# A change to a kernel

A Trainium2 kernel in raw Bass. Each change is traced through the code before it is run; then its result is given, and at the end why.

## The inputs

From the reference program:

~~~python
D_MODEL = 1024
BATCH = 1
SEQ = 256
DEPTH = 2
EPS = 1e-5
HEAD_DIM = 64
SSD_HEADS = 8
SSD_WIDTH = SSD_HEADS * HEAD_DIM
SSD_GROUPS = 2
SSD_STATE = 128
SSD_CHUNK = 128
CONV_K = 4
XBC_WIDTH = SSD_WIDTH + 2 * SSD_GROUPS * SSD_STATE
MOBA_HEADS = 4
MOBA_WIDTH = MOBA_HEADS * HEAD_DIM
MOBA_BLOCK = 256
MOBA_TOPK = 3
MOBA_QBLOCK = 64
SWA_HEADS = 4
SWA_KV_HEADS = 2
SWA_WIDTH = SWA_HEADS * HEAD_DIM
SWA_KV_WIDTH = SWA_KV_HEADS * HEAD_DIM
SWA_WINDOW = 128
SWA_BLOCK = 128
MIX_WIDTH = SSD_WIDTH + MOBA_WIDTH + SWA_WIDTH
N_IN = SSD_WIDTH + XBC_WIDTH + SSD_HEADS + 3 * MOBA_WIDTH + SWA_WIDTH + 2 * SWA_KV_WIDTH
PEER_HEADS = 8
PEER_TOPK = 16
PEER_NKEYS = 128
PEER_EXPERTS = PEER_NKEYS * PEER_NKEYS
PEER_DKEY = 256
PEER_HALF = PEER_DKEY // 2
PEER_CHUNK = 128
NSA_HEADS = 8
NSA_HEAD_DIM = 64
NSA_KV_HEADS = 2
NSA_GROUP = NSA_HEADS // NSA_KV_HEADS
NSA_WIDTH = NSA_HEADS * NSA_HEAD_DIM
KV_WIDTH = NSA_KV_HEADS * NSA_HEAD_DIM
CMP_LEN = 32
CMP_STRIDE = 16
def setup_inputs(seed=0):
    out = dict(first_inputs(seed))
    for name, value in second_inputs(seed + 1).items():
        if name != "x":
            out[name + "_2"] = value
    return out
def setup_inputs(seed=0):
    import zlib
    import numpy as np
    out = dict(_drawn_inputs(seed))
    spreads = {}
    factors = {'norm2_g': 2.884,
     'conv_b': 4.935,
     'ssd_norm_g': 3.953,
     'moba_norm_g': 4.514,
     'swa_sinks': 3.444,
     'swa_norm_g': 4.372,
     'ffn1_pre_g_2': 2.911,
     'ffn1_post_g_2': 3.714,
     'nsa_out_g_2': 3.427,
     'ret_gn_g_2': 6.096,
     'mix_post_g_2': 3.098,
     'xa_pre_g_2': 3.483,
     'xa_post_g_2': 3.343,
     'ffn2_pre_g_2': 5.3,
     'ffn2_post_g_2': 7.359}
    for name, (base, spread) in spreads.items():
        noise = np.random.default_rng([zlib.crc32(name.encode()), seed]).standard_normal(out[name].shape)
        drawn = base * np.exp(spread * noise) if base else spread * noise
        out[name] = __import__('jax').numpy.asarray(drawn.astype(out[name].dtype))
    for name, factor in factors.items():
        out[name] = (out[name] * factor).astype(out[name].dtype)
    return out
~~~

## The kernel

This version passes the check below. Parts that the changes do not touch are left out, as marked.

~~~python
from contextlib import ExitStack
import concourse.bass as bass
import numpy as np
from concourse import mybir
F32 = mybir.dt.float32
F32R = mybir.dt.float32r
BF16 = mybir.dt.bfloat16
U32 = mybir.dt.uint32
ALU = mybir.AluOpType
ACT = mybir.ActivationFunctionType
AX = mybir.AxisListType
P = 128
DEPTH = 2
D = 1024
T = 256
TT = T // P
KC = D // P
NBLK = 512
TILE = KC * NBLK
RING = 4
ADA_DVE = 6
PART = TILE // 2
NEG = -1e30
LOWEST = -3.0e38
HD = 64
# ... lines 26 to 39 left out
D_FF = 2816
FC = D_FF // P
NSA_H, NSA_G = 8, 2
NCMP = (T - 32) // 16 + 1
JP = 16
# ... lines 45 to 62 left out
        self.next = 0
        self.fills = {}
        self.tiles = {}
        self.parts = {}
        self.last_part = {}
    def fill(self, name, n, bank=None, times=1, parts=0, of=None, last=None, start=0):
        for i in range(start, start + n):
            b = self.next if bank is None else bank + i
            if bank is None:
                self.next = (b + 1) % 8
            self.fills[name, i] = (b, self.count[b], self.fill_count[b])
            self.count[b] += times
            if last:
                self.last_part[name, i] = name, last[i]
            elif parts:
                self.last_part[name, i] = of or name, i if parts == 1 else i // 2 * parts + parts - 1
            else:
                self.fill_count[b] += times
# ... lines 81 to 86 left out
def plan_first(before=None):
# ... lines 88 to 138 left out
def plan_second(before):
    p = Plan([c + b for c, b in zip(before.count, before.bank_base)], 0)
    p.fill_base = [c + b for c, b in zip(before.fill_count, before.fill_base)]
    for f in ("f1", "f2"):
        if f == "f2":
# ... lines 144 to 166 left out
            p.fill("oT", 4)
            p.fill("nout", 4, last=(2, 2, 3, 3))
            p.fill("xk", 4, parts=1)
            p.fill("xv", 4, parts=2)
            p.fill("xT", 4)
            p.fill("xq", 4, parts=1)
            p.fill("xS", XH)
            p.fill("xPT", XH)
            p.fill("xO", XH)
# ... lines 176 to 183 stand in the diff
    assert len(p.parts) % 4 == 0
    return p
# ... lines 186 to 197 left out
class At:
    def __init__(self, plan, l, banks_filled, banks_emptied, tiles_landed, tiles_used, ps, ring, part):
        self.plan, self.l, self.part = plan, l, part
        self.bf, self.be, self.tl, self.tu = banks_filled, banks_emptied, tiles_landed, tiles_used
        self.ps, self.ring = ps, ring
    def bank(self, name, i=0):
        return self.ps[:, self.plan.fills[name, i][0], :]
# ... lines 205 to 207 left out
    def free(self, name, i=0, it=0):
        b, n = self._use(name, i, it)
        return self.be[b], n + 1
    def filled(self, name, i=0, it=0):
        if (name, i) in self.plan.last_part:
            return self.part(self.plan, self.l, *self.plan.last_part[name, i]).done()
        b, _, n = self.plan.fills[name, i]
        return self.bf[b], self.l * self.plan.fill_count[b] + it + (self.plan.fill_base[b] + n + 1)
    def emptied(self, name, i=0, it=0):
        b, n = self._use(name, i, it)
        return self.be[b], n + 2
    def fill_sem(self, name, i=0):
        return self.bf[self.plan.fills[name, i][0]]
    def empty_sem(self, name, i=0):
        return self.be[self.plan.fills[name, i][0]]
# ... lines 223 to 241 left out
class Part:
# ... lines 243 to 251 left out
        return self.sems["upper_used"], self._count(0)
    def upper_copied(self):
        return self.sems["lower_ready"], self._count(RAW - SPLIT)
    def upper(self):
        return self.sems["upper_ready"], self._count(0)
    def lower_free(self):
        return self.sems["parts_done"], self._count(0)
    def lower(self):
        return self.sems["lower_ready"], self._count(RAW)
    def done(self):
        return self.sems["parts_done"], self._count(SPLIT)
# ... lines 263 to 268 left out
def two_mixers_and_peer_then_nsa_retention_memory(nc, a, out, gates_dram, mem_dram, ada_dram):
# ... lines 270 to 273 left out
    with ctx:
# ... lines 275 to 280 left out
        work_at = -(-nc.sbuf_base // 32) * 32
        work = sb("work", 16384)
        scr_at = -(-nc.sbuf_base // 32) * 32
        scr = sb("scr", 6144)
# ... lines 285 to 290 left out
        hT_at = -(-nc.sbuf_base // 32) * 32
# ... lines 292 to 303 left out
        upper_ready, upper_used = sem("upper_ready"), sem("upper_used")
        lower_ready, parts_done = sem("lower_ready"), sem("parts_done")
# ... lines 306 to 312 left out
        def S(name):
            if name not in signals:
                signals[name] = sem(name)
            return signals[name]
        def expert_part(l, it, n):
            return Part(it + (firsts[l].turn_base + firsts[l].turns - TURNS), n, piece_sems)
        def part(plan, l, name, i, after=0):
            return Part(l * plan.turns + plan.turn_base, plan.parts[name, i] + after, piece_sems)
# ... lines 321 to 330 left out
        def view(buf, at_, n, pat=None, **kw):
            v = buf[:, at_:at_ + n]
            return v.rearrange(pat, **kw) if pat else v
# ... lines 334 to 375 left out
        ada_row = [scr[0:1, c:c + NBLK // 2] for c in (512, 5888)]
        def ada_sub(s):
            return view(work, 14336 + NBLK * (s % 4), NBLK)
        gates_in = view(scr, 768, 4096, "p (b g i t) -> p b g i t", b=2, g=16, i=8)
        gact = [view(b, at_ + 1024 * j, 1024, "p (u c t) -> p u c t", u=2, c=2)
                for b, at_, n in ((mod, 2048, 3), (rowp, 0, 3), (work, 0, 14)) for j in range(n)]
        def parts_at(name, shape, at_):
            return nc.alloc_sbuf_tensor_at(name, shape, F32R, offset=at_)
        raw = ring[:, 0:2, :].rearrange("p s (r n) -> p (s r) n", r=2)
        upper = parts_at("weights_upper", [P, 2, PART], ring_at + 4 * 2 * TILE)
        lower = parts_at("weights_lower", [P, 2, PART], ring_at + 4 * 3 * TILE)
        hT_up = parts_at("hT_upper", [P, KC, T], hT_at)
        hT1 = hT_up, parts_at("hT1_lower", [P, KC, T], mod_at)
# ... lines 389 to 394 stand in the diff
               parts_at("positions_lower", [P, 2, JP, 30], work_at + 4 * 8688))
# ... lines 396 to 401 stand in the diff
        qr = view(work, 3072, 1024, "p (c t) -> p c t", c=4)
        kr = view(work, 4096, 1024, "p (c t) -> p c t", c=4)
        vr = view(work, 5120, 1024, "p (a n) -> p a n", a=TT)
# ... lines 405 to 407 left out
        sel = [view(b, at_ + 384 * j, 384) for b, at_, n in
               ((work, 10800, 3), (work, 1024, 2), (scr, 3072, 2), (work, 14336, 1)) for j in range(n)]
        ro = view(work, 3072, 1024, "p (a n) -> p a n", a=TT)
        Zsum = view(scr, 2048, 960, "p (s j n) -> p s j n", s=2, j=JP)
        retm = view(work, 14832, RH * 384, "p (h n) -> p h n", h=RH)
        memnT = view(scr, 0, 2048, "p (c t) -> p c t", c=KC)
# ... lines 414 to 452 left out
                sp.sem_inc(S("held"), 1)
# ... lines 454 to 456 left out
            sp.sem_inc(S("held"), 1)
# ... lines 458 to 520 left out
        def _(g):
# ... lines 522 to 532 left out
            for l in range(DEPTH):
                g.wait_ge(*part(firsts[l], 0, "wq", 7).lower())
                for n in range(2 * CHOOSE + SPLIT):
                    p_ = expert_part(l, 0, n)
# ... lines 537 to 541 left out
        def _(pe):
            mm = nc.tensor.matmul
# ... lines 544 to 552 left out
                    pe.sem_inc(S("held"), 1)
# ... lines 554 to 562 left out
            def scaled_transposes(k, name, value, busy=0):
                if busy:
                    keep_busy(k, name, busy)
                for t in range(TT):
                    pe.wait_ge(S("diag"), value + (t + 1))
                    pe.sem_inc(S("held"), 1)
                    for i in range(4):
                        if t == 0:
                            pe.wait_ge(*k.free(name, i))
                        for e in range(2):
                            c = 2 * i + e
                            m = mm(k.bank(name, i)[:, (2 * e + t) * P:(2 * e + t + 1) * P],
                                   x[:, t, c * P:(c + 1) * P], diag[:, t, :], start=True, stop=True,
                                   skip_group_check=True)
                        if t == TT - 1:
                            m.then_inc(k.fill_sem(name, i), 1)
            def wait_for_half(fresh, half, c):
                k, name, signal, value, *turned = fresh
                if half == 0:
                    pe.wait_ge(S(signal), value + ((c // 2 + 2) % 4 if turned else c // 2) + 1)
                else:
                    pe.wait_ge(*k.emptied(name, c // 2))
            def halves_of(p_, c):
                return (w[:, p_.r % SPLIT, :].rearrange("p (c n) -> p c n", c=c) for w in (upper, lower))
            def by_feature(p_, bank, src, fresh=None):
                up, lo = halves_of(p_, KC)
                pe.wait_ge(*p_.upper())
                for e in range(2):
                    for n in range(2):
                        for c in range(KC):
                            if fresh and e == 0 and c % 2 == 0:
                                wait_for_half(fresh, n, c)
                            s_ = src[n] if fresh else src[1 - n]
                            m = mm(bank[:, e * T:(e + 1) * T], up[:, c, e * P:(e + 1) * P], s_[:, c, :],
                                   start=(e == 0 and n == 0 and c == 0), stop=False, skip_group_check=True)
                m.then_inc(upper_used, 1)
                pe.wait_ge(*p_.lower())
                for e in range(2):
                    for c in range(KC):
                        m = mm(bank[:, e * T:(e + 1) * T], lo[:, c, e * P:(e + 1) * P], src[0][:, c, :],
                               start=False, stop=(c == KC - 1), skip_group_check=True)
                m.then_inc(parts_done, 1)
# ... lines 605 to 610 stand in the diff
                    pe.wait_ge(*k.free(name, fill + t))
                for i in range(first_tile, tiles):
                    p_ = part(k.plan, l, name, tile + i)
                    up, lo = halves_of(p_, 4)
                    mine = range(4 * i, min(4 * i + 4, chunks))
                    pe.wait_ge(*p_.upper())
                    for t in range(TT):
                        for n in range(2):
# ... lines 619 to 626 stand in the diff
                                       skip_group_check=True)
                    m.then_inc(upper_used, 1)
                    pe.wait_ge(*p_.lower())
                    for t in range(TT):
                        for c in mine:
                            m = mm(k.bank(name, fill + t)[:, 0:cols], src[0][:, c, t * P:(t + 1) * P],
                                   lo[:, c - 4 * i, 0:cols], start=False, stop=(c == chunks - 1),
                                   skip_group_check=True)
                    m.then_inc(parts_done, 1)
            def half_by_token(k, l, name, i, src=hT2, fresh=None):
                nb, later = i % 2, i // 2
                first_c = KC // 2 * (1 - later)
                p_ = part(k.plan, l, name, i)
                up, lo = halves_of(p_, 4)
                for t in range(TT if not later else 0):
                    pe.wait_ge(*k.free(name, 2 * nb + t))
                pe.wait_ge(*p_.upper())
                for t in range(TT):
                    for n in range(2):
                        for c in range(4):
                            if fresh and nb == 0 and t == 0 and c % 2 == 0:
                                wait_for_half(fresh, n, first_c + c)
# ... lines 649 to 651 left out
                m.then_inc(upper_used, 1)
                pe.wait_ge(*p_.lower())
# ... lines 654 to 657 left out
                m.then_inc(parts_done, 1)
# ... lines 659 to 675 left out
            for l in range(DEPTH):
# ... lines 677 to 686 left out
                        pe.sem_inc(S("held"), 1)
# ... lines 688 to 775 left out
                for i in range(4):
                    if i % 2 == 0:
                        signal, banks = ("att_out", (2, 3)) if i == 0 else ("ssd_out", (0, 1))
# ... lines 779 to 797 left out
                def ada_rows(n):
                    for tile in range(ADA_TILES if l + 1 < DEPTH else 0):
                        if ada_sub_step(KC * tile + KC - 1) + 2 == n:
                            pe.wait_ge(*k.free("row", 0, tile))
                            pe.wait_ge(S("ada_used"), KC * tile + KC)
                            mm(k.bank("row")[0:1, :], ones[:, 0:1], ada_acc[tile % 2], start=True, stop=True,
                               skip_group_check=True).then_inc(k.fill_sem("row"), 1)
# ... lines 805 to 827 left out
                for i in range(4):
                    pe.wait_ge(*k.free("acc", i))
                    mm(k.bank("acc", i), zeros, cst[:, 0:NBLK], start=True, stop=False, skip_group_check=True)
                def second_layer(n, t, u):
                    p_ = expert_part(l, 0, n)
                    up, lo = halves_of(p_, 2)
                    def one_pass(src, w):
                        for c in range(2):
                            for t_ in range(TT):
                                for dh in range(2):
                                    m = mm(k.bank("acc", 2 * t_ + dh), src[:, u, c, t_ * P:(t_ + 1) * P],
                                           w[:, c, dh * NBLK:(dh + 1) * NBLK], start=False, stop=False,
                                           skip_group_check=True)
                        return m
                    pe.wait_ge(*p_.upper())
                    pe.wait_ge(S("gated"), l * (2 * TURNS) + t * 2 + (u + 1))
                    one_pass(hid_lo, up)
                    one_pass(hid_up, up).then_inc(upper_used, 1)
                    pe.wait_ge(*p_.lower())
                    one_pass(hid_up, lo).then_inc(parts_done, 1)
# ... lines 848 to 851 left out
                for i in range(4):
                    mm(k.bank("acc", i)[:, 0:2], zeros, cst[:, 0:2], start=False, stop=True,
                       skip_group_check=True).then_inc(k.fill_sem("acc", i), 1)
            with pe.Fori(0, DEPTH) as l:
                k = at(second, l)
# ... lines 857 to 866 stand in the diff
                    parts_by_feature(k, l, "nin", i, fresh=(k, "nT", "upper_gain", (l * 4 + 1) * 4))
                def all_scores(name, c0):
                    for i in range(NSA_H):
# ... lines 870 to 875 left out
                def all_values(name, turned, src, c0):
                    pe.wait_ge(*k.free(name, 0))
                    pe.wait_ge(*k.free(name, 1))
                    for i in range(NSA_H):
                        pe.wait_ge(*k.emptied(turned, i))
# ... lines 881 to 885 left out
                pe.wait_ge(*k.emptied("nin", 5))
# ... lines 887 to 891 left out
                for i in range(4):
                    pe.wait_ge(*k.emptied("ret", i))
                for i in range(RH):
                    pe.wait_ge(*k.free("rS", i))
# ... lines 896 to 913 left out
                for i in range(4):
                    s = i // 2
                    p_ = part(second, l, "cw1", i)
                    up, lo = halves_of(p_, JP // 2)
                    def one_pass(z, w, start=False, stop=False):
                        for j in range(JP // 2):
                            m = mm(k.bank("hid")[0:30, s * T:(s + 1) * T], z[:, s, JP // 2 * (i % 2) + j, :],
                                   w[:, j, :], start=(start and j == 0), stop=(stop and j == JP // 2 - 1),
                                   skip_group_check=True)
# ... lines 923 to 933 left out
                pe.sem_inc(S("held"), 1)
# ... lines 935 to 974 left out
                for t in range(TT):
                    pe.wait_ge(*k.free("cO", t))
                    for g_ in range(2):
                        m = mm(k.bank("cO", t)[:, g_ * T:(g_ + 1) * T], cPT[:, (2 * t + g_) * P:(2 * t + g_ + 1) * P],
                               vcbd[:, g_, :, :].rearrange("p r d -> p (r d)"), start=True, stop=True,
                               skip_group_check=True)
                    m.then_inc(k.fill_sem("cO", t), 1)
                for i in range(4):
                    if i % 2 == 0:
                        signal, banks = ("ret_out", (2, 3)) if i == 0 else ("nsa_out", (0, 1))
# ... lines 985 to 1012 left out
                for i in range(XH):
                    pe.wait_ge(*k.emptied("xPT", i))
                    pe.wait_ge(*k.free("xO", i))
                    for e in range(2):
                        for c in range(2):
                            v0 = i * 2 * P + e * P
                            m = mm(k.bank("xO", i)[:, e * T:(e + 1) * T], vx[:, c, v0:v0 + P],
                                   PTx[:, i, c * T:(c + 1) * T], start=(c == 0), stop=(c == 1),
                                   skip_group_check=True)
                    m.then_inc(k.fill_sem("xO", i), 1)
# ... lines 1023 to 1026 left out
        def _(act):
# ... lines 1028 to 1037 left out
            def take(k, name, i, dst, func=ACT.Copy, src=None, **kw):
                act.wait_ge(*k.filled(name, i))
                f(dst, k.bank(name, i) if src is None else src, func, **kw).then_inc(k.empty_sem(name, i), 1)
# ... lines 1041 to 1048 left out
            def upper_part(p_):
                act.wait_ge(*p_.landed())
                act.wait_ge(*p_.upper_free())
                act.wait_ge(*p_.upper_copied())
                f(upper[:, p_.r % SPLIT, :], raw[:, p_.r, :], ACT.Copy).then_inc(upper_ready, 1)
            def parts_ahead(plan, l, name, first_, n):
                for i in range(first_, first_ + n):
                    if plan.parts[name, i] + SPLIT < len(plan.parts):
                        upper_part(part(plan, l, name, i, after=SPLIT))
            def upper_tokens(k, name, signal, banks=range(4)):
                for i in banks:
                    act.wait_ge(*k.filled(name, i))
                    f(hT_up[:, 2 * i:2 * i + 2, :].rearrange("p c t -> p (c t)"), k.bank(name, i), ACT.Copy)\
                        .then_inc(S(signal), 1)
            act.dma_start(craw, a["c"]).then_inc(S("c_in"), 16)
            act.dma_start(cst[:, :], a["const1"]).then_inc(S("const_in"), 16)
            act.wait_ge(S("c_in"), 16)
            f(cT, craw, ACT.Silu).then_inc(S("cond"), 1)
            act.dma_start(x[:, :, :], a["x"][0].rearrange("(a p) n -> p a n", a=TT)).then_inc(S("x_in"), 16)
# ... lines 1068 to 1099 left out
                def ahead(name, first_, n=1):
                    parts_ahead(firsts[l], 0, name, first_, n)
# ... lines 1102 to 1112 left out
                act.sem_inc(S("held"), 1)
# ... lines 1114 to 1182 left out
                    act.sem_inc(S("held"), 1)
# ... lines 1184 to 1230 left out
            def rows(l, name, n, signal):
                act.dma_start(mod[:, R2[name]:R2[name] + n],
                              a["row2"][bass.ds(l, 1), R2[name]:R2[name] + n].broadcast_to([P, n]))\
                    .then_inc(S(signal), 16)
# ... lines 1235 to 1247 left out
            with act.Fori(0, DEPTH) as l:
                k = at(second, l)
                def upper_gains(name, g0):
                    for i in range(4):
                        act.wait_ge(*k.filled(name, i))
                        act.sem_inc(S("held"), 1)
                        for c in (2 * i, 2 * i + 1):
                            m = f(hT_up[:, c, :], k.bank(name, i)[:, (c % 2) * T:(c % 2 + 1) * T], ACT.Copy,
                                  scale=colp[:, g0 + c:g0 + c + 1])
                        m.then_inc(S("upper_gain"), 1)
                def ahead(name, first_, n=1):
                    parts_ahead(second, l, name, first_, n)
                def before(n, t):
# ... lines 1261 to 1263 left out
                def after(n, name, i, factor):
                    if i == 2:
                        act.wait_ge(S("first_half"), (l * 4 + (n + 1)) * TT)
                        act.sem_inc(S("held"), 1)
                    act.wait_ge(*k.filled(name, i))
# ... lines 1269 to 1273 left out
                upper_part(part(second, l, "f1gu", 0))
                rows(l, "f2", D, "row_f2_in")
                act.wait_ge(S("col_in"), l * 16 + 16)
                act.sem_inc(S("held"), 1)
                def ffn(name, n):
                    upper_gains(name + "T", K2[name])
                    if name == "f1":
                        upper_part(part(second, l, "f1gu", 1))
                    else:
                        for i in range(4):
                            act.wait_ge(*k.emptied("f2T", i))
                        act.dma_start(colp[:, 0:K2["end"]],
# ... lines 1286 to 1298 stand in the diff
                        after(n, name + "d", i, 0.5)
                ffn("f1", 0)
                for t in range(TT):
                    before(1, t)
# ... lines 1303 to 1312 left out
                for t in range(TT):
                    act.wait_ge(*k.filled("nsv", t))
                    act.sem_inc(S("held"), 1)
                    f(stat(152 + 24 * t, 24), k.bank("nsv", t)[:, 256:280], ACT.Sigmoid)
                for t in range(TT):
                    f(vt2[:, t, 0:256], k.bank("nsv", t)[:, 0:256], ACT.Copy).then_inc(k.empty_sem("nsv", t), 1)
# ... lines 1319 to 1330 left out
                act.wait_ge(*k.filled("hid"))
                f(hidc[0:30, :], k.bank("hid")[0:30, :], ACT.Silu).then_inc(k.empty_sem("hid"), 1)
# ... lines 1333 to 1336 left out
                f(stat(264, 8), stat(256, 8), ACT.Sqrt).then_inc(S("ret_rstd"), 1)
                act.wait_ge(S("cmax"), l + 1)
                f(cS[:, :], cS[:, :], ACT.Exp).then_inc(S("cexp"), 1)
                ahead("rg", 1)
                for t in range(TT):
                    take(k, "rg", t, gr[:, t, :], ACT.Silu)
                upper_tokens(k, "oT", "upper2", (2, 3))
                root("two", l + 1)
                upper_tokens(k, "oT", "upper2", (0, 1))
                for i in range(4):
                    if i % 2 == 0:
                        ahead("nout", i, 2)
                    after(1, "nout", i, 1.0)
                for i in range(4):
                    ahead("xk", i)
                    take(k, "xk", i, kx[:, 2 * i:2 * i + 2, :])
                    if i < TT:
                        before(2, i)
# ... lines 1355 to 1363 left out
                for i in range(XH):
# ... lines 1365 to 1367 left out
                        m = f(Px[:, i, t * T:(t + 1) * T], k.bank("xS", i)[:, t * T:(t + 1) * T], ACT.Exp,
                              bias=st[:, 272 + j:273 + j], accum_out=st[:, 280 + j:281 + j])
                    m.then_inc(k.empty_sem("xS", i), 1)
                for i in range(XH):
                    take(k, "xPT", i, PTx[:, i, :])
                upper_tokens(k, "xO", "upper2")
                for i in range(4):
                    if i % 2 == 0:
                        ahead("xo", i, 2)
                    after(2, "xo", i, 1.0)
                for t in range(TT):
                    before(3, t)
# ... lines 1380 to 1383 left out
        def _(v):
            def mean_squares(parts, n):
                for j, (src, junk) in enumerate(parts):
                    v.tensor_tensor_reduce(out=junk, in0=src, in1=src, scale=1.0 / n[j], scalar=0.0, op0=ALU.mult,
                                           op1=ALU.add, accum_out=SS[:, j:j + 1])
# ... lines 1389 to 1394 left out
            def take(k, name, i, dst, src=None, scale=1.0):
                v.wait_ge(*k.filled(name, i))
                v.tensor_scalar(dst, k.bank(name, i) if src is None else src, scale, None, ALU.mult)\
                    .then_inc(k.empty_sem(name, i), 1)
            def masked_max(k, name, i, bias, dst, heads, top):
                v.wait_ge(*k.filled(name, i))
                v.sem_inc(S("held"), 1)
                for t in range(TT):
                    c = slice(0, P) if t == 0 else slice(P, 3 * P)
                    j = top + t * heads + i
                    m = v.tensor_tensor_reduce(out=dst[:, c], in0=k.bank(name, i)[:, c], in1=bias[:, c],
                                               scale=1.0, scalar=LOWEST, op0=ALU.add, op1=ALU.max,
                                               accum_out=st[:, j:j + 1])
                m.then_inc(k.empty_sem(name, i), 1)
            def lower_part(p_):
                s = p_.r % SPLIT
                v.wait_ge(*p_.upper())
                v.wait_ge(*p_.lower_free())
                v.tensor_tensor(lower[:, s, :], raw[:, p_.r, :], upper[:, s, :].bitcast(F32), ALU.subtract)\
                    .then_inc(lower_ready, 1)
            def parts_ahead(plan, l, name, first_, n):
                for i in range(first_, first_ + n):
                    if plan.parts[name, i] + SPLIT < len(plan.parts):
                        lower_part(part(plan, l, name, i, after=SPLIT))
            def lower_tokens(k, name, lower_, signal, before, banks=range(4)):
                for n, i in enumerate(banks):
                    v.wait_ge(S(signal), before + (n + 1))
                    v.tensor_tensor(lower_[:, 2 * i:2 * i + 2, :].rearrange("p c t -> p (c t)"), k.bank(name, i),
                                    hT_up[:, 2 * i:2 * i + 2, :].bitcast(F32).rearrange("p c t -> p (c t)"),
                                    ALU.subtract).then_inc(k.empty_sem(name, i), 1)
            v.wait_ge(S("const_in"), 16)
            v.wait_ge(S("cond"), 1)
            v.memset(SS, 1.0)
            v.memset(RS, 1.0)
# ... lines 1429 to 1431 left out
            for l in range(DEPTH):
# ... lines 1433 to 1442 left out
                def modulated(shift, signal):
# ... lines 1444 to 1447 left out
                    for t in range(TT):
                        v.tensor_tensor(h[:, t, :], h[:, t, :], mod[:, shift:shift + D], ALU.add)\
                            .then_inc(S(signal), 1)
                for i in range(0 if l else 12):
                    if i == RING:
                        v.wait_ge(S("par1_in"), 32)
                        v.wait_ge(S("x_in"), 16)
                        v.sem_inc(S("held"), 1)
# ... lines 1456 to 1491 left out
                def ahead(name, first_, n=1):
                    parts_ahead(firsts[l], 0, name, first_, n)
                lower_tokens(k, "hT", hT1[1], "upper1", l * 12)
                ahead("xbc", 0, 4)
                r, nr, ab, u, y, d_, ln, dt, aa = (stat(24 + 16 * j, 16) for j in range(9))
# ... lines 1497 to 1671 left out
                v.sem_inc(S("held"), 1)
# ... lines 1673 to 1761 left out
                        v.sem_inc(S("held"), 1)
# ... lines 1763 to 1793 left out
                            v.sem_inc(S("held"), 1)
# ... lines 1795 to 1818 left out
            with v.Fori(0, DEPTH) as l:
                k = at(second, l)
                def ahead(name, first_, n=1):
                    parts_ahead(second, l, name, first_, n)
# ... lines 1823 to 1847 left out
                        v.sem_inc(S("held"), 1)
# ... lines 1849 to 1866 left out
                def gains(name, g0, value):
                    for i in range(4):
                        v.wait_ge(S("upper_gain"), value + (i + 1))
                        v.sem_inc(S("held"), 1)
                        for c in (2 * i, 2 * i + 1):
                            m = v.scalar_tensor_tensor(out=hT2[1][:, c, :],
                                                       in0=k.bank(name, i)[:, (c % 2) * T:(c % 2 + 1) * T],
                                                       scalar=colp[:, g0 + c:g0 + c + 1],
                                                       in1=hT2[0][:, c, :].bitcast(F32), op0=ALU.mult,
                                                       op1=ALU.subtract)
                        m.then_inc(k.empty_sem(name, i), 1)
                def ffn(name, n):
                    gains(name + "T", K2[name], (l * 4 + n) * 4)
                    if name == "f1":
                        lower_next("f1gu", 1)
                        v.wait_ge(S("const2_in"), 48)
                        v.memset(cPad[:, :], 0.0)
# ... lines 1884 to 1900 stand in the diff
                    if name == "f2":
                        v.wait_ge(S("row_f2_in"), l * 16 + 16)
                        v.sem_inc(S("held"), 1)
# ... lines 1904 to 1914 left out
                for s in range(2):
                    i = 2 + s
                    ahead("nin", i)
                    v.wait_ge(*k.filled("nin", i))
                    b = k.bank("nin", i).rearrange("p (g t) -> p g t", g=2)
                    v.tensor_copy(Z[0:HD, 2 * s:2 * s + 2, :], b[0:HD])
                    v.tensor_copy(Z[HD:P, 2 * s:2 * s + 2, 0:T - 1], b[HD:P, :, 1:T]).then_inc(k.empty_sem("nin", i), 1)
# ... lines 1922 to 1950 left out
                def combine(name, br):
                    for t in range(TT):
# ... lines 1953 to 1955 left out
                        if br == 2:
                            dst = onsa[:, t, :].rearrange("p (h d) -> p h d", d=HD)
# ... lines 1958 to 2025 left out
                v.tensor_tensor(cS, k.bank("cS")[:, 0:240], cb3, ALU.add).then_inc(k.empty_sem("cS"), 1)
# ... lines 2027 to 2029 left out
                v.tensor_tensor(c3, c3, column(stat(120, 16), NCMP), ALU.subtract).then_inc(S("cmax"), 1)
# ... lines 2031 to 2041 left out
                def maxima(name, top, signal):
# ... lines 2043 to 2045 left out
                    v.tensor_scalar(stat(top + 16, 16), stat(top, 16), -1.0, None, ALU.mult).then_inc(S(signal), 1)
# ... lines 2047 to 2053 left out
                v.wait_ge(*k.filled("cPT"))
                v.tensor_copy(cPT[:, :], k.bank("cPT")).then_inc(k.empty_sem("cPT"), 1)
                ahead("rg", 0, 2)
                v.drain()
                for t in range(TT):
                    v.wait_ge(*k.emptied("rg", t))
                    v.tensor_tensor(h[:, t, 512:D], ro[:, t, :], gr[:, t, :], ALU.mult).then_inc(S("ret_out"), 1)
                combine("cO", 0)
                lower_tokens(k, "oT", hT2[1], "upper2", l * 8, (2, 3))
                mean_squares([(onsa[:, t, :], tmpB[:, t, :]) for t in range(TT)], [512] * TT)
                rstd("two", l + 1, EPS2)
                for t in range(TT):
                    v.scalar_tensor_tensor(out=h[:, t, 0:512], in0=onsa[:, t, :], scalar=RS[:, t:t + 1],
                                           in1=mod[:, R2["nsa"]:R2["nsa"] + 512], op0=ALU.mult, op1=ALU.mult)\
                        .then_inc(S("nsa_out"), 1)
                ahead("nout", 0)
                lower_tokens(k, "oT", hT2[1], "upper2", l * 8 + 2, (0, 1))
                ahead("nout", 1)
                v.wait_ge(S("mem_back"), 16)
                for c in range(KC):
                    v.tensor_scalar(memT2[0][:, c, :], memnT[:, c, :], colp[:, K2["mem"] + c:K2["mem"] + c + 1], None,
                                    ALU.mult)
                v.drain()
                for c in range(KC):
                    m = v.scalar_tensor_tensor(out=memT2[1][:, c, :], in0=memnT[:, c, :],
                                               scalar=colp[:, K2["mem"] + c:K2["mem"] + c + 1],
                                               in1=memT2[0][:, c, :].bitcast(F32), op0=ALU.mult, op1=ALU.subtract)
# ... lines 2081 to 2089 left out
                for i in range(XH):
                    v.wait_ge(*k.filled("xS", i))
# ... lines 2092 to 2096 left out
                for i in range(XH):
                    v.wait_ge(*k.emptied("xS", i))
                    v.reciprocal(stat(288 + 2 * i, 2), stat(280 + 2 * i, 2))
                    v.drain()
                    for t in range(TT):
                        p_ = Px[:, i, t * T:(t + 1) * T]
                        m = v.tensor_scalar(p_, p_, stat(288 + 2 * i + t, 1), None, ALU.mult)
                    m.then_inc(S("xprob"), 1)
                lower_tokens(k, "xO", hT2[1], "upper2", l * 8 + 4)
                ahead("xo", 0, 2)
                first_half(2, 1.0)
                post_norm(2, "xo", R2["xa"])
                ahead("xo", 2)
                ffn("f2", 3)
                v.drain().then_inc(S("second_done"), 1)
# ... lines 2112 to 2147 left out
def weight_tiles(w, rows=D):
    kk, n = w.shape
    kg, nb = -(-kk // D), -(-n // NBLK)
# ... lines 2151 to 2155 left out
def t_tiles(w):
    kk, n = w.shape
    kg, nb = -(-kk // (4 * P)), -(-n // NBLK)
# ... lines 2159 to 2163 left out
def kernel(**inputs):
# ... lines 2165 to 2169 left out
    for l in range(DEPTH):
# ... lines 2171 to 2182 left out
        gu = [np.stack([f_tiles(p[f"ffn{f}_w_{s}_2"][l]) for s in ("gate", "up")], 1).reshape(FC, P, PART)
# ... lines 2184 to 2212 left out
    mem_dram = nc.dram_tensor("memory", (P, KC * T), F32, kind="Internal").ap()
# ... lines 2214 to 2217 left out
~~~

## The check

Each version is built for the chip and then run in the instruction-level simulator with its race detector on. The run must end, and the outputs must be finite and agree with the reference within bounds. A version can fail by a data race, a semaphore race, a deadlock, NaN or inf, wrong values, a read of memory that it has not written, or a refusal by the build. The simulator fills memory that was never written with NaN and refuses most reads of bytes that still belong to an earlier tile.

## Change 1, to the kernel above

~~~diff
--- before.py
+++ after.py
@@ -176,8 +176,9 @@
             p.fill("xo", 4, parts=2)
         p.parted(f + "gu", FC)
         p.parted(f + "d", 12)
+        p.next += p.next % 2
         p.fill(f + "T", 4)
-        p.fill(f + "gu", FC, parts=1)
+        p.fill(f + "gu", 2 * FC, last=[i // 2 for i in range(2 * FC)])
         p.fill(f + "d", 4, parts=6)
     p.turns = len(p.parts) // 4
     p.turn_base = before.turn_base + before.turns
@@ -389,6 +390,9 @@
         hid_up = parts_at("hidden_upper", [P, 2, 2, T], h_at)
         hid_lo = parts_at("hidden_lower", [P, 2, 2, T], h_at + 4 * 4 * T)
         hT2 = hT_up, parts_at("hT2_lower", [P, KC, T], work_at + 4 * 12288)
+        step = (hT_at - work_at - 4 * 12288) // (4 * T)
+        hT2_span = parts_at("hT2_span", [P, step + KC, T], work_at + 4 * 12288)
+        hT2_both = [hT2_span[:, c:c + step + 1:step, :] for c in range(KC)]
         hid2 = (parts_at("ffn_upper", [P, FC, T], work_at),
                 parts_at("ffn_lower", [P, FC, T], work_at + 4 * FC * T))
         Zp2 = (parts_at("positions_upper", [P, 2, JP, 30], work_at + 4 * 7728),
@@ -396,6 +400,7 @@
         memT2 = (parts_at("memT_upper", [P, KC, T], work_at),
                  parts_at("memT_lower", [P, KC, T], work_at + 4 * 10240))
         sgate = view(scr, 2048, 1024, "p (b n) -> p b n", b=2)
+        sup = view(scr, 3072, 1024, "p (b n) -> p b n", b=2)
         qn = view(work, 0, 1024, "p (c t) -> p c t", c=4)
         Z = view(work, 1024, 1024, "p (c t) -> p c t", c=4)
         kk = view(work, 2048, 1024, "p (c t) -> p c t", c=4)
@@ -605,6 +610,33 @@
             def parts_by_feature(k, l, name, i, src=hT2, fresh=None):
                 pe.wait_ge(*k.free(name, i))
                 by_feature(part(k.plan, l, name, i), k.bank(name, i), src, fresh if i == 0 else None)
+            def doubled_by_feature(k, l, name, i, fresh):
+                p_ = part(k.plan, l, name, i)
+                up, lo = halves_of(p_, KC)
+                banks = [k.bank(name, 2 * i + e) for e in range(2)]
+                for e in range(2):
+                    pe.wait_ge(*k.free(name, 2 * i + e))
+                pe.wait_ge(*p_.upper())
+                for e in range(2):
+                    w = up[:, :, e * P:(e + 1) * P]
+                    if i == 0:
+                        for n in range(2):
+                            for c in range(KC):
+                                if e == 0 and c % 2 == 0:
+                                    wait_for_half(fresh, n, c)
+                                m = mm(banks[e][:, (1 - n) * T:(2 - n) * T], w[:, c, :], hT2[n][:, c, :],
+                                       start=(n == 0 and c == 0), stop=False, skip_group_check=True)
+                    else:
+                        for c in range(KC):
+                            m = mm(banks[e].rearrange("p (n t) -> p n t", n=2), w[:, c, :], hT2_both[c],
+                                   start=(c == 0), stop=False, skip_group_check=True)
+                m.then_inc(upper_used, 1)
+                pe.wait_ge(*p_.lower())
+                for e in range(2):
+                    for c in range(KC):
+                        m = mm(banks[e][:, T:2 * T], lo[:, c, e * P:(e + 1) * P], hT2[0][:, c, :],
+                               start=False, stop=(c == KC - 1), skip_group_check=True)
+                m.then_inc(parts_done, 1)
             def parts_by_token(k, l, name, tile, fill, tiles=2, chunks=KC, cols=NBLK, src=hT2, fresh=None,
                                 made=None, first_tile=0):
                 for t in range(TT if first_tile == 0 else 0):
@@ -619,8 +651,8 @@
                             for c in mine:
                                 if fresh and t == 0 and c % 2 == 0:
                                     wait_for_half(fresh, n, c)
-                                if made and t == 0 and n == 0 and c % 2 == 0:
-                                    pe.wait_ge(*k.emptied(made, c + 1))
+                                if made is not None and t == 0 and n == 0 and c % 2 == 0:
+                                    pe.wait_ge(S("hidden"), made + (c // 2 + 1))
                                 s_ = src[n] if fresh else src[1 - n]
                                 m = mm(k.bank(name, fill + t)[:, 0:cols], s_[:, c, t * P:(t + 1) * P],
                                        up[:, c - 4 * i, 0:cols], start=(n == 0 and c == 0), stop=False,
@@ -857,10 +889,10 @@
                 def ffn(f, n):
                     scaled_transposes(k, f + "T", (l * 4 + n) * TT, busy=5 if n else 8)
                     for i in range(FC):
-                        parts_by_feature(k, l, f + "gu", i, fresh=(k, f + "T", "upper_gain", (l * 4 + n) * 4))
+                        doubled_by_feature(k, l, f + "gu", i, (k, f + "T", "upper_gain", (l * 4 + n) * 4))
                     for nb in range(2):
                         parts_by_token(k, l, f + "d", 6 * nb, 2 * nb, tiles=6, chunks=FC, src=hid2,
-                                       made=f + "gu" if nb == 0 else None)
+                                       made=l * FC + n // 3 * (FC // 2) if nb == 0 else None)
                 ffn("f1", 0)
                 scaled_transposes(k, "nT", (l * 4 + 1) * TT, busy=6)
                 for i in range(6):
@@ -1286,13 +1318,23 @@
                                       a["col2"][bass.ds(l + 1, 1)].rearrange("o p n -> p (o n)"))\
                             .then_inc(S("col_in"), 16)
                     for i in range(0, FC, 2):
+                        j = i // 2
+                        past = n // 3 * (FC // 2) + j
+                        def first_halves(dst, part_):
+                            for e in range(2):
+                                act.wait_ge(*k.filled(name + "gu", 2 * part_ + e))
+                                act.sem_inc(S("held"), 1)
+                                m = f(dst[:, e * T:(e + 1) * T], k.bank(name + "gu", 2 * part_ + e)[:, 0:T], ACT.Copy)
+                            m.then_inc(S("first_halves"), 1)
                         ahead(name + "gu", i)
-                        act.wait_ge(*k.filled(name + "gu", i))
-                        if i >= 4:
-                            act.wait_ge(*k.emptied(name + "gu", i - 3))
-                        f(sgate[:, i // 2 % 2, :], k.bank(name + "gu", i), ACT.Silu)\
-                            .then_inc(k.empty_sem(name + "gu", i), 1)
+                        if past >= 2:
+                            act.wait_ge(S("hidden"), l * FC + (past - 1))
+                        first_halves(sgate[:, j % 2, :], i)
                         ahead(name + "gu", i + 1)
+                        act.wait_ge(S("gate_sum"), l * FC + (past + 1))
+                        act.sem_inc(S("held"), 1)
+                        f(sgate[:, j % 2, :], sgate[:, j % 2, :], ACT.Silu).then_inc(S("gate_silu"), 1)
+                        first_halves(sup[:, j % 2, :], i + 1)
                     for i in range(4):
                         if i % 2 == 0:
                             ahead(name + "d", 3 * i, 6)
@@ -1884,17 +1926,30 @@
                         v.memset(hidrep.rearrange("p k g n -> p (k g n)"), 0.0)
                     else:
                         ahead("xo", 3)
+                    def halves_added(dst, i):
+                        for e in range(2):
+                            if e == 0:
+                                v.wait_ge(S("first_halves"), l * (2 * FC) + (n // 3 * FC + i + 1))
+                                v.sem_inc(S("held"), 1)
+                            d_ = dst[:, e * T:(e + 1) * T]
+                            v.tensor_tensor(d_, k.bank(name + "gu", 2 * i + e)[:, T:2 * T], d_, ALU.add)\
+                                .then_inc(k.empty_sem(name + "gu", 2 * i + e), 1)
                     for i in range(0, FC, 2):
-                        ahead(name + "gu", i, 2)
-                        v.wait_ge(*k.emptied(name + "gu", i))
-                        v.wait_ge(*k.filled(name + "gu", i + 1))
-                        gate_, up_ = sgate[:, i // 2 % 2, :], k.bank(name + "gu", i + 1)
+                        gate_, up_ = sgate[:, i // 2 % 2, :], sup[:, i // 2 % 2, :]
+                        ahead(name + "gu", i)
+                        halves_added(gate_, i)
+                        v.drain().then_inc(S("gate_sum"), 1)
+                        ahead(name + "gu", i + 1)
+                        halves_added(up_, i + 1)
+                        v.drain()
+                        v.wait_ge(S("gate_silu"), l * FC + (n // 3 * (FC // 2) + i // 2 + 1))
+                        v.sem_inc(S("held"), 1)
                         v.tensor_tensor(hid2[0][:, i:i + 2, :].rearrange("p c t -> p (c t)"), up_, gate_, ALU.mult)
                         v.tensor_tensor(gate_, up_, gate_, ALU.mult)
                         v.drain()
                         v.tensor_tensor(hid2[1][:, i:i + 2, :].rearrange("p c t -> p (c t)"), gate_,
                                         hid2[0][:, i:i + 2, :].bitcast(F32).rearrange("p c t -> p (c t)"),
-                                        ALU.subtract).then_inc(k.empty_sem(name + "gu", i + 1), 1)
+                                        ALU.subtract).then_inc(S("hidden"), 1)
                     ahead(name + "d", 0, 8)
                     first_half(n, 0.5)
                     ahead(name + "d", 8, 2)
~~~

### Trace

1. The diff, in order.
 - Plan: `p.next` is raised to even before each `f?T`. `gu` becomes 2·FC = 44 bank fills instead of 22, two per weight part.
 - Buffers: `hT2_span`/`hT2_both` alias bytes from work+12288 words up to the end of `hT_up`. `sup` takes scr words 3072 to 4096.
 - PE: `doubled_by_feature` replaces `parts_by_feature` for gu. `made` becomes a number, waited on through `S("hidden")`.
 - ACT: copies first halves to `sgate`/`sup`, then applies Silu in place. It uses `first_halves`, `gate_sum`, `gate_silu` and `hidden`.
 - DVE: `halves_added`, drains, and `hidden` incremented by the last subtract.

2. Plan. `Plan(..., 0)` is read as starting at bank 0. f1T takes banks 0–3. gu fills 0..43 start at bank 4, so fill 0 is in bank 4, fill 4 in bank 0 and fill 43 in bank 7. f1d then takes 0–3. `last=[i // 2 ...]` gives fills 2i and 2i+1 last part i, and `filled` then waits on `parts_done` of that part. `fill_count` is untouched by both the old `parts=1` form and the new `last` form, and `count` grows by one per fill.

3. Could `p.next += p.next % 2` give 8? Only if f2 begins with next = 7, where `self.count[8]` would be indexed. At f1 it adds 0. For f2 the fills lie partly in the left-out lines 144–166, so the value cannot be formed. The automatically placed fills from f1d to xo shift together by 22 fills mod 8, which is −2, so their relative bank order is kept.

4. Does the first part write the same layout as later ones? For i = 0, n = 0 uses `hT2[0]` (upper tokens) into columns T:2T with start at c = 0; n = 1 uses the lower tokens into 0:T. The start clears written bits over the whole bank, as the Trainium skill's PSUM page states, so the other half's first matmul finds clear bits and overwrites. For i ≥ 1, `hT2_span[:, c:c+step+1:step, :]` yields rows c and c+step. Row c is hT2_lower chunk c (the base is its address) and row c+step is hT_up chunk c. Thus n = 0 is lower into 0:T and n = 1 is upper into T:2T. The layouts agree. The lo·upper pass adds into T:2T. The sum of both halves is the old three-term product. The output is 512 fp32 columns, exactly one bank.

5. Is `step` exact? work is 16384 words = 65536 bytes and scr 24576, together 90112 = 88·1024 bytes; 4·12288 = 49152 = 48·1024. The visible part of the distance gives step 40 and an element stride of 10240. Allocations in lines 285–290 may add more. A remainder mod 1024 would misaddress the upper tokens, and a stride of 32768 elements would not fit the encoding. Those lines are left out; nothing printed contradicts either requirement. Later dims step inside the partition, so the pattern is of a legal kind.

6. Are span reads ordered after their writers? Part 0 waits, for e = 0, c = 0,2,4,6 and both n, on `upper_gain` and on `emptied` of each fT bank, the latter signalled by the DVE subtract. PE does matmuls in program order, so parts 1–21 follow.

7. Bank handover. PE waits `free` for 2i and 2i+1. ACT waits `filled` for each, reads 0:T of both, and increments `first_halves` on the second copy. DVE waits l·44 + n//3·22 + i + 1: first part 1, middle part 10 gives 11, last part 21 gives 22, f2 first 23, l = 1 first 45. ACT increments once per part, 44 per layer, so these match. ScalarE's queue is strict FIFO, so the e = 0 copy precedes the signal. DVE therefore reads T:2T only after both ACT reads, which rules out an ACT–DVE collision in one bank. Each fill gets exactly one `empty_sem` increment, now always from DVE.

8. Pair counts. FC//2 = 11, so past is 0..10 in f1 and 11..21 in f2.
 - `gate_sum`: DVE drain increments once per pair; ACT waits l·22 + past + 1.
 - `gate_silu`: once per pair; DVE waits l·22 + 11·(n//3) + i/2 + 1. Pair 5 of f2 gives 17 on both sides.
 - `hidden`: once per pair, 22 per layer. PE's `made` is 0 or 11 plus l·22; chunk c needs c//2 + 1. Chunk 20 needs 11, the last pair. `made is not None` is needed because the base can be 0 or a loop value, and it is used.

9. Slot reuse. ACT writes `sgate[j%2]` for past ≥ 2 after hidden ≥ past − 1, meaning pair past − 2 is finished. `sup` is written after the same wait. At f2's j = 0, past = 11, the wait covers ten pairs, yet f1's pair 10 also used slot 0. Is that reader unordered? ACT first waits for f2gu part 0, which follows `diag` and gains that DVE issues after f1's d phase, itself fed by all 11 `hidden` signals. It closes through PE. The l = 1 start closes the same way.

10. In-place chains. DVE adds into `sgate` and drains, which carries `gate_sum`; ACT's Silu follows; DVE waits `gate_silu` before reading. `sup` sums are drained before the multiply. The old drain between writing `gate_`/`hid2[0]` and the subtract stays. `hidden` rides on the subtract, after the drained upper write, so PE's reads of both hid2 halves are covered.

11. Deadlock, pair i. ACT: `ahead(i)`, first halves i, `ahead(i+1)`, gate_sum, Silu, first halves i+1. DVE: `ahead(i)`, add i, gate_sum, `ahead(i+1)`, add i+1, gate_silu. DVE's lower part for i+1 needs ACT's upper part from `ahead(i+1)`, which ACT issues before waiting on gate_sum. That needs PE's upper pass on part i+1, whose weights came from `ahead(i−1)` on both engines and whose banks were last used by part i−3, an earlier pair emptied by DVE (i−4 for part i). PE runs ahead without needing this pair's results. No cycle at i = 0, 10 or 20.

12. Does `sup` overlap live data? Printed scr users include memnT 0–2048, Zsum 2048–3008, `sel`, which is used between f1 and f2, and first-phase `gates_in`, which ends before f1. The locations of `cPad` and `hidrep`, cleared before the gu loop, are left out. No printed buffer is live in 3072–4096 during either ffn. Operands: DVE takes one PSUM and one SBUF input, legal.

13. No printed line fails. The riskiest new access is the strided `hT2_both` read; the layout match of step 4 and the waits of step 6 close it as far as the unseen addresses allow. The remaining risk is unseen: `step`, an odd `next` of 7, scr neighbours, and reuse of the new semaphore names. The forecast is a pass.

Verdict before the run: it passes the check (chance of passing: 69 in 100).

### Result

The version read memory that it had not written, or went out of bounds.

~~~text
RuntimeError: Attempt to read data for sbuf tensor hT2_span_58 (id: 27) accessed memory that's potentially conflicting with
  - hT_upper_53 (line 384, 
~~~

## Trying a fix

The read is through `hT2_span_58`, id 27; the bytes conflict with `hT_upper_53`, allocated at line 384, the `return` inside `parts_at`. The message is cut after that. ACT writes the upper tokens through `hT_up`, and DVE writes the lower ones through `hT2_lower`. Part 0 reads both by those names, but from part 1 on `hT2_both[c]` reads rows c and c + step through a third allocation, made by the change's `hT2_span = parts_at(...)` line. Equal addresses do not make it the owner: the bytes still belong to the tensors that wrote them. To keep the joint matmul, the repair must put writers and readers under one allocation for both halves. Slicing `hT_up` and `hT2[1]` out of the span covers every user of those names and keeps the joint matmul; `hT1` inherits the upper slice.

~~~diff
--- before.py
+++ after.py
@@ -386,11 +386,11 @@
         upper = parts_at("weights_upper", [P, 2, PART], ring_at + 4 * 2 * TILE)
         lower = parts_at("weights_lower", [P, 2, PART], ring_at + 4 * 3 * TILE)
-        hT_up = parts_at("hT_upper", [P, KC, T], hT_at)
+        step = (hT_at - work_at - 4 * 12288) // (4 * T)
+        hT2_span = parts_at("hT2_span", [P, step + KC, T], work_at + 4 * 12288)
+        hT_up = hT2_span[:, step:step + KC, :]
         hT1 = hT_up, parts_at("hT1_lower", [P, KC, T], mod_at)
         hid_up = parts_at("hidden_upper", [P, 2, 2, T], h_at)
         hid_lo = parts_at("hidden_lower", [P, 2, 2, T], h_at + 4 * 4 * T)
-        hT2 = hT_up, parts_at("hT2_lower", [P, KC, T], work_at + 4 * 12288)
-        step = (hT_at - work_at - 4 * 12288) // (4 * T)
-        hT2_span = parts_at("hT2_span", [P, step + KC, T], work_at + 4 * 12288)
+        hT2 = hT_up, hT2_span[:, 0:KC, :]
         hT2_both = [hT2_span[:, c:c + step + 1:step, :] for c in range(KC)]
         hid2 = (parts_at("ffn_upper", [P, FC, T], work_at),
~~~

Both token halves are then written and read as slices of `hT2_span`, so the strided read meets its own bytes. No space is added. The risks are that the span also covers scr and whatever lies between, which is harmless only if ownership goes by accessed bytes; that a remainder in `step` would move `hT_up`; and that left-out code needs a tensor rather than a slice. Later ffn steps of the change have also not been shown to run. A pass is likelier than not. Chance of passing: 77 in 100.

The patched version passed the check.

The pass confirms that both halves of `hT2`, written and read as slices of `hT2_span`, satisfy the ownership check; it was not run on a chip. With `step` exact, which rests on left-out lines, addresses, instructions and waits are as before, so the patch only quiets the check. It adds no order and gives up nothing of the change. The forecast's worry about scr under the span did not come true. No other printed place needs the same mending.

## Why change 1 failed

The rule comes from the check: most reads, this matmul's among them, may reach bytes only through the allocation that they belong to, and here that is the one that wrote them. Before the change, ACT, DVE and PE all reached the tokens through `hT_up` and `hT2[1]`, so the names agreed.

Waits are unchanged, and so are addresses if the division in `step` is exact; in that case the repair cures no wrong data. A chip would then see the same ordered bytes, and the Trainium skill's SBUF page lets a later dim step along the partition. By the printed code only the checker objects; no chip run is shown.

The trace in hindsight. Step 6 is true in what it says but stopped short. It asked "Are span reads ordered after their writers?" and closed on the `upper_gain` and `emptied` waits. Those settle order, not ownership. Step 4 had already said that "Row c is hT2_lower chunk c (the base is its address) and row c+step is hT_up chunk c", taking equal addresses to be enough.

The printed code showed the fault: in the failing version `hT2_span` occurs only in its allocation and in `hT2_both`, and `hT2_both` only as a matmul operand, so nothing writes under that name. The check states that most reads of bytes that still belong to an earlier tile are refused.

Step 13's "No printed line fails" is false for the same reason, and it named this very read as the riskiest while closing it on layout and waits. Its "The remaining risk is unseen" is false too, since the deciding lines were printed. Of step 5's two worries about `step`, the pass settles one: the patched version computes the same `step`, keeps the same stride and passes. It does not settle the remainder, because `hT_up` now starts at row `step` of the span, so writers and readers agree even if the division is not exact.

To carry over. When a change reads existing bytes through a new overlapping allocation, list the writes made under that allocation's name before its first read; matching addresses and correct waits do not satisfy this simulator's ownership check.
